# A change to a kernel

A Trainium2 kernel in raw Bass. Each change is traced through the code before it is run; then its result is given, and at the end why.

## The inputs

From the reference program:

~~~python
D_MODEL = 1024
BATCH = 1
SEQ = 512
DEPTH = 2
MLA_HEADS = 8
MLA_NOPE = 64
MLA_ROPE = 32
MLA_V = 64
Q_LORA = 384
KV_LORA = 256
MLA_WIDTH = MLA_HEADS * MLA_V
DIL_PAIRS = ((128, 1), (512, 4), (2048, 16))
DIL_GROUPS = 3
DIL_HEADS = 8
DIL_HD = 64
DIL_WIDTH = DIL_HEADS * DIL_HD
ROT_DIM = DIL_HD // 4
MIX_WIDTH = MLA_WIDTH + DIL_WIDTH
ROPE_THETA = 500000.0
Q_BLOCK = 128
EPS = 1e-6
IN_SPLITS = (Q_LORA, KV_LORA, MLA_ROPE, MLA_WIDTH, 3 * DIL_GROUPS * DIL_WIDTH, DIL_WIDTH)
IN_WIDTH = Q_LORA + KV_LORA + MLA_ROPE + MLA_WIDTH + 3 * DIL_GROUPS * DIL_WIDTH + DIL_WIDTH
DEPTH_2 = 1
CHUNK = 64
N_HEADS = 16
N_KV_HEADS = 4
HEAD_DIM = 64
WINDOW = 128
WINDOW_CHUNKS = WINDOW // CHUNK
N_BUCKETS = 32
MAX_DISTANCE = 128
LRU_WIDTH = D_MODEL
LRU_BLOCKS = 16
LRU_BLOCK = LRU_WIDTH // LRU_BLOCKS
CONV_WIDTH = 4
LRU_C = 8.0
D_FF = 2816
RMS_EPS = 1e-6
Q_W = N_HEADS * HEAD_DIM
KV_W = N_KV_HEADS * HEAD_DIM
IN_W = Q_W + 2 * KV_W + 2 * LRU_WIDTH
N_BRANCHES = 2
def setup_inputs(seed=0):
    out = dict(first_inputs(seed))
    for name, value in second_inputs(seed + 1).items():
        if name != "x":
            out[name + "_2"] = value
    return out
def setup_inputs(seed=0):
    import zlib
    import numpy as np
    out = dict(_drawn_inputs(seed))
    spreads = {}
    factors = {'norm_g': 8.0,
     'q_norm_g': 8.0,
     'kv_norm_g': 8.0,
     'rg_a_b_2': 3.678,
     'attn_sinks_2': 8.0,
     'ffn2_post_g_2': 3.554}
    for name, (base, spread) in spreads.items():
        noise = np.random.default_rng([zlib.crc32(name.encode()), seed]).standard_normal(out[name].shape)
        drawn = base * np.exp(spread * noise) if base else spread * noise
        out[name] = __import__('jax').numpy.asarray(drawn.astype(out[name].dtype))
    for name, factor in factors.items():
        out[name] = (out[name] * factor).astype(out[name].dtype)
    return out
~~~

## The kernel

This version passes the check below. Parts that the changes do not touch are left out, as marked.

~~~python
from contextlib import ExitStack
import numpy as np
import concourse.bass as bass
from concourse import mybir
F32 = mybir.dt.float32
F32R = mybir.dt.float32r
BF16 = mybir.dt.bfloat16
ALU = mybir.AluOpType
ACT = mybir.ActivationFunctionType
AX = mybir.AxisListType
P = 128
S = 512
D = 1024
NT = S // P
KD = D // P
DEPTH = 2
HEADS = 8
NOPE, ROPE, HD = 64, 32, 64
QL, KVL = 384, 256
QT, KT_KV = QL // P, KVL // P
QK_MLA = NOPE + ROPE
GROUPS = 3
CW = 256
# ... lines 24 to 42 left out
NVEC = sum(n for _, n in VECTORS)
FIRST = VECTORS[0][1]
def vec_col(name):
    at = 0
    for n, k in VECTORS:
        if n == name:
            return at
        at += k
    raise KeyError(name)
# ... lines 52 to 55 left out
        self.chunks = []
        self.chunk = {}
        self.acc = {}
        self.nacc = 0
        self.pair = {}
# ... lines 61 to 67 left out
        self.mul, self.hi, self.lo = {}, {}, {}
# ... lines 69 to 71 left out
        self.item_at = {}
# ... lines 73 to 83 left out
        self.pair[key] = 3
# ... lines 85 to 93 left out
        self.pair[key] = pair
# ... lines 95 to 101 left out
        self.pair[key] = 2 + key[1] % 2
# ... lines 103 to 117 left out
        self.chunk[key] = len(self.chunks)
# ... lines 119 to 147 left out
        for it in items:
# ... lines 149 to 165 left out
        self.item_at[name] = (start, len(self.items))
# ... lines 167 to 172 left out
    pl = Plan()
    for k in range(NT):
        pl.aside(("xt", k), "a", 2 + k % 2)
    for L in range(DEPTH):
# ... lines 177 to 228 left out
    for key in RECURRENCE_ORDER:
# ... lines 230 to 276 left out
        key = (f, "fout", p)
        pl.by[key] = "x"
        pl.reuse[f, "w2", p] = pl.last[p]
        pl.last[p] = key
    if f == "f1":
        pl.norm((f, "post"), KD, False)
def build_program(nc, a, out):
    pl = make_plan()
    ctx = ExitStack()
    with ctx:
        def sem(name):
            return ctx.enter_context(nc.semaphore(name))
        at = [(nc.sbuf_base + 63) // 64 * 64]
        def place(name, shape, dt=F32, offset=None):
            size = 4 if dt != BF16 else 2
            for n in shape[1:]:
                size *= n
            if offset is None:
                offset = at[0]
                at[0] += (size + 31) // 32 * 32
            return nc.alloc_sbuf_tensor_at(name, shape, dt, offset=offset)
        X = place("X", [P, KD, S])
        u_at = at[0]
        UH = place("UH", [P, KD, S], F32R)
# ... lines 301 to 306 stand in the diff
        PT = place("PT", [P, 2, 2 * S])
        arena_at = at[0]
        ARENA = place("ARENA", [P, 20480])
        HH = place("HH", [P, 2, 2, S], F32R, offset=arena_at + 22 * 2048)
        HL = place("HL", [P, 2, 2, S], F32R, offset=arena_at + 22 * 2048 + 8192)
        TMP = place("TMP", [P, 2, S])
        sq_at = at[0]
        SQ = place("SQ", [P, 2, S])
        QRH = place("QRH", [P, 2, S], F32R, offset=sq_at)
        RB = place("RB", [P, S])
        IDN = place("IDN", [P, P])
        ONES = place("ONES", [P, P])
        G = place("G", [P, NVEC])
        small_at = at[0]
# ... lines 321 to 342 left out
        def view(first, *shape):
            n = 1
            for s in shape:
                n *= s
            v = ARENA[:, first:first + n]
            if len(shape) == 2:
                v = v.rearrange("p (a b) -> p a b", a=shape[0])
            if len(shape) == 3:
                v = v.rearrange("p (a b c) -> p a b c", a=shape[0], b=shape[1])
            return v
        QK = view(0, 2 * GROUPS, 2, S)
        VD = ARENA[:, 6144:6144 + 3072].rearrange("p (g t c) -> p g t c", g=GROUPS, t=NT)
        VDB = view(14336, NT, CW)
        OUN = view(9216, 4, 2, S)
        CATD = place("CATD", [P, 4, 2, S], F32R, offset=arena_at + 4 * 9216)
        GA = view(13312, NT, S)
        VRES = view(13312, NT, CW)
        GB = view(15360, NT, S)
        RCOS = view(15360, 1, S)
        RSIN = view(15360 + S, 1, S)
        TAB = view(17408, 4, S)
        MASK = place("MASK", [P, 5, 2 * P], BF16, offset=arena_at + 4 * 19456)
        CH = place("CH", [P, 5, S], F32R, offset=arena_at)
        CL = place("CL", [P, 5, S], F32R, offset=arena_at + 5 * 2048)
        RB_CKV = view(10 * S, S)
        KRO = view(11 * S, 1, S)
        C5 = place("C5", [P, 5, S], offset=prob_at)
# ... lines 370 to 375 stand in the diff
        RLB = view(10 * S, 2 * NT, HD)
        ROWS = PR[:, 0, 0:256].rearrange("p (a b) -> p a b", a=2)
        XIN = view(0, NT, D)
        THIRD = view(9216, 2048)
        XT = view(15360, NT, D)
        GROW = view(15360 + NT * D, 2, S)
        HID = view(0, 22, S)
        FT = view(0, KD, S)
        RFIN = view(15360, S)
        XF = place("XF", [P, KD, S], offset=u_at + KD * S * 4)
        LA = view(0, KD, S)
        LV = view(4096, KD, S)
        L2 = view(8192, KD, S)
        QS = view(12288, KD, S)
        K2 = view(16384, KVH, S)
        RGW = view(16384, 2, KD, HD)
# ... lines 392 to 421 left out
        def bank(i, n=1):
            return PS[:, i * S:(i + n) * S]
        def pair(key):
            return bank(2 * pl.pair[key], 2).rearrange("p (a b) -> p a b", a=2)
# ... lines 426 to 434 left out
        bias_out = sem("bias_out")
        bias_in = sem("bias_in")
        rg_in = sem("rg_in")
# ... lines 438 to 443 stand in the diff
        stack_hi = sem("stack_hi")
        stack_lo = sem("stack_lo")
        stack_zero = sem("stack_zero")
        w_hi = sem("w_hi")
        w_split = sem("w_split")
# ... lines 449 to 464 left out
        krope_ready = sem("krope_ready")
# ... lines 466 to 471 left out
        pv_done = sem("pv_done")
# ... lines 473 to 483 left out
        cat_lo = sem("cat_lo")
# ... lines 485 to 566 left out
        def landing(c):
            return sum(32 if key[0] in ("vv", "vw") else 16 for key, *_ in pl.chunks[c % 2 + 2:c + 1:2])
        def staged(c, columns):
            return THIRD[:, 0:columns] if c == 2 else WS[:, c % 2, 0:columns]
        def half_of(t, x):
            return t.rearrange("p (k x n) -> p x k n", k=KD // 2, x=2)[:, x]
        def first_part(t, c, f):
            return slot(t, c, KD, CW)[:, 2 * f:2 * f + 2, :]
        def slot(t, c, kt, n):
            return t[:, c % 2, 0:kt * n].rearrange("p (k n) -> p k n", k=kt)
        def query_cut(t, c):
            of = slot(t, c, QT, 4 * QK_MLA).rearrange("p k (h w) -> p k h w", h=4)
            return of[:, :, :, 0:NOPE], of[:, :, :, NOPE:]
        def query_put(t, c):
# ... lines 581 to 592 stand in the diff
            return slot(t, c, KT_KV, 4 * CW)[:, k, :].rearrange("p (w h n) -> p w h n", h=HEADS, w=2)
        def rows_of(b):
            return slice(b * HD, (b + 1) * HD)
        def by_residue(ap):
# ... lines 597 to 665 left out
        def quarter(i):
            return slice(i * ROPE, (i + 1) * ROPE)
# ... lines 668 to 705 left out
        def _(sp):
            for f in range(4):
# ... lines 708 to 710 left out
                for c in range(2):
                    sp.dma_start(slot(WS, c, KD, CW)[:, 2 * f:2 * f + 2, :],
                                 chunk_source(pl.chunks[c][0])[:, 2 * f:2 * f + 2, :]).then_inc(first_in[f][c], 16)
            for x, src in enumerate(chunk_source(pl.chunks[2][0])):
                sp.dma_start(half_of(THIRD, x), src).then_inc(landed[0], 16)
            at_row = VECTORS[0][1]
            n_dma = 0
            for name, n in VECTORS[1:]:
                src = a[name]
                src = src.rearrange("(k p) -> k p", p=P) if len(src.shape) == 1 else (
# ... lines 721 to 723 left out
                while done < n:
                    r = at_row % P
                    m = min(n - done, P - r)
                    sp.dma_start(ROWS[r:r + m, at_row // P, :], src[done:done + m, :]).then_inc(consts_in, 16)
# ... lines 728 to 731 left out
            def load(c, src):
                key, kt, n, _ = pl.chunks[c]
                sp.wait_ge(w_split, c - 1)
                if key[0] in ("vv", "vw"):
                    for x, of_x in enumerate(src):
                        sp.dma_start(half_of(WS[:, c % 2, :], x), of_x).then_inc(landed[c % 2], 16)
                    return
                sp.dma_start(slot(WS, c, kt, n), src).then_inc(landed[c % 2], 16)
# ... lines 740 to 750 left out
            def load_ffn(f, w1, w3, w2):
                base = pl.chunk[f, "w1", 0]
                def body(i):
                    for b, w in enumerate((w1, w3)):
                        sp.wait_ge(w_split, 2 * i + (base + b - 1))
# ... lines 756 to 785 left out
        def _(pool):
# ... lines 787 to 794 left out
            def split_in(name):
                c0 = pl.chunk[filler_of[name]]
                if name[0] == "mla":
                    pool.wait_ge(pt_dve, pl.item_at[name][0] + 9)
                for c in range(c0 + (1 if name[0] == "mla" else 2), c0 + 3):
                    pool.wait_ge(landed[c % 2], landing(c))
                    pool.wait_ge(acc_ready, pl.acc[pl.chunks[c - 2][3]])
                    pool.wait_ge(w_hi, c)
                    nc.gpsimd.tensor_copy(WH[:, c % 2, :], WS[:, c % 2, :]).then_inc(w_hi, 1)
                    pool.wait_ge(w_hi, c + 1)
                    pool.wait_ge(w_split, c)
                    nc.gpsimd.tensor_tensor(WL[:, c % 2, :], WS[:, c % 2, :], WH[:, c % 2, :].bitcast(F32),
                                            ALU.subtract).then_inc(w_split, 1)
            pool.wait_ge(small_dve, 3)
            pool.dma_start(BSCR, BROW).then_inc(bias_out, 16)
            for L in range(DEPTH):
                for hh in range(2):
                    if hh:
                        split_in(("dil", L, hh))
# ... lines 814 to 817 left out
                    for r in range(NT):
                        of_r = VSCR.rearrange("(i r) c -> r i c", r=NT)[r]
                        pool.dma_start(VD[32 * r:32 * r + 32, 0, 0:3, :], of_r[16:112].rearrange("(b l) c -> l b c", b=3)
                                       ).then_inc(v0_in, 16)
                        for x in range(2):
                            p0 = 64 * x + 16 * r
# ... lines 824 to 829 stand in the diff
                        ins = nc.gpsimd.memset(QRS[quarter(i), 2 * g + 1, :].bitcast(F32), 0.0)
                ins.then_inc(stack_zero, 1)
                split_in(("mla", L))
            pool.wait_ge(fin_done, KD)
# ... lines 834 to 839 left out
            def residual(first, old, c):
                for k in range(2, KD):
                    pool.wait_ge(scaled_ready, first + k + 1)
                    nc.gpsimd.tensor_tensor(X[:, k, :], old[:, k, :], SUMMED[k][:, :], ALU.add).then_inc(x_new, 1)
                part = slice(2 * 512, 3 * 512)
                pool.wait_ge(piece_hi, 3 * (first // KD) + 3)
                nc.gpsimd.tensor_tensor(WL[:, c % 2, part], WS[:, c % 2, part], WH[:, c % 2, part].bitcast(F32),
                                        ALU.subtract).then_inc(piece_lo, 1)
# ... lines 848 to 867 left out
        def _(pe):
# ... lines 869 to 881 left out
            def three_as_split(name, k, parts):
                pe.wait_ge(hi_done, pl.hi[name, k])
# ... lines 884 to 886 left out
                pe.wait_ge(lo_done, pl.lo[name, k])
# ... lines 888 to 890 left out
            def weights(c):
                pe.wait_ge(w_split, c + 1)
            def feature_major(key, tiles=((0, P), (P, P)), new=None, norm=None, between=None, order=range(KD)):
                c = pl.chunk[key]
                take_pair(key)
                weights(c)
                acc = pair(key)
                uh, ul = operand(key)
                for step, k in enumerate(order):
                    if norm:
                        norm_between(norm, k)
                    if between:
                        between(k)
                    if new and new[0] == "cat":
                        pe.wait_ge(cat_lo, pl.val[("mla" if k < 4 else "dil", new[1], k % 4)])
                    parts = [(acc[0:n, m, :], slot(WH, c, KD, CW)[:, k, c0:c0 + n],
                              slot(WL, c, KD, CW)[:, k, c0:c0 + n], uh(k), ul(k), step == 0, step == KD - 1)
                             for m, (c0, n) in enumerate(tiles)]
                    if new and new[0] != "cat":
                        last = three_as_split(new, k, parts)
                        continue
                    for part in parts:
                        last = three(*part)
                last.then_inc(acc_ready, 1)
# ... lines 915 to 936 left out
            def value_half(w, L, hh, part):
# ... lines 938 to 951 left out
                for k in range(KD // 2):
                    for t in (2, 3, 0, 1):
# ... lines 954 to 956 left out
                        row = KD // 2 * part + k
# ... lines 958 to 979 left out
            def norm_between(name, k):
                at_ = 6 if name == ("x", 1) else 5
# ... lines 982 to 1000 left out
            def attention(name, filler):
# ... lines 1002 to 1004 left out
                def scores(n):
# ... lines 1006 to 1013 left out
                    for b, c0, w, q, k, start in score_products(it):
                        acc = bank(2 * pl.pair["item", n] + b)
                        last[b] = nc.tensor.matmul(acc[:, c0:c0 + w], q, k, start=start, stop=True,
                                                   skip_group_check=True)
# ... lines 1018 to 1044 left out
                def values(n):
# ... lines 1046 to 1058 left out
                    for dst, k, v, start, stop in value_products(it):
                        last = nc.tensor.matmul(dst, v, turned_block(n, k), start=start, stop=stop,
                                                skip_group_check=True)
# ... lines 1062 to 1087 left out
            def ffn(f):
# ... lines 1089 to 1098 left out
                def up(i, first, turned=False):
                    for b, w in enumerate(("w1", "w3")):
# ... lines 1101 to 1105 left out
                        pe.wait_ge(w_split, 2 * i + (c0 + b + 1))
# ... lines 1107 to 1182 left out
            nc.tensor.transpose(bank(7)[:, 0:FIRST], ROWS[0:FIRST, 0, :], IDN[0:FIRST, 0:FIRST]).then_inc(small_pe, 1)
# ... lines 1184 to 1195 left out
            def first_step(c, k):
                key = pl.chunks[c][0]
                pe.wait_ge(lo_done, pl.lo[("x", 0), k])
# ... lines 1199 to 1229 left out
            def weights_spread(L, j):
                key = ("wb", L, j)
                if j == 0:
                    results_taken(pl.item_at["dil", L, 1][1])
                else:
                    pe.wait_ge(dve_out, pl.dve_out["wb", L, j - 1])
                pe.wait_ge(wb_ready, 4 * L + j + 1)
                for part in range(2):
                    for t in range(NT):
                        last = nc.tensor.transpose(by_residue(pair(key)[:, part, :])[:, :, 32 * t:32 * t + 32],
                                                   WBT[:, j % 2, NT * part + t, :], IDN[:, :])
                last.then_inc(acc_ready, 1)
            for L in range(DEPTH):
                rest = None
                for hh in range(2):
                    for i, (w, g) in enumerate(DILATED_ORDER[hh]):
# ... lines 1246 to 1254 left out
                        else:
                            feature_major((w, L, hh, g), new=("x", L) if hh == 0 and i == 0 else None,
                                          norm=("x", L) if hh == 0 and i == 1 else None,
                                          between=rest if i == 0 else None)
                    pe.wait_ge(rope_done, pl.rope["k", L, hh, 2])
                    values_of = "vv" if hh else "vw"
                    def gate_beside():
                        pe.wait_ge(act_out, pl.act_out[values_of, L, hh, "two"])
                        feature_major(("gb", L, 1 - hh))
                    rest = attention(("dil", L, hh), gate_beside)
# ... lines 1265 to 1271 stand in the diff
                    if k == 0:
                        norm_sum(("cq", L), QT)
                    if k == 1:
# ... lines 1275 to 1278 left out
                feature_major(("ga", L, 1), between=latent_norms)
                def queries_expanded(c, dst, c0):
                    for k in range(QT):
                        pe.wait_ge(lo_done, pl.lo[("cq", L), k])
                        last = three(dst, slot(WH, c, QT, 4 * QK_MLA)[:, k, c0:c0 + P],
                                     slot(WL, c, QT, 4 * QK_MLA)[:, k, c0:c0 + P],
                                     CH[:, k, :], CL[:, k, :], k == 0, k == QT - 1)
                    return last
                pe.wait_ge(dve_out, pl.dve_out["wb", L, 3])
                for u in range(2):
                    key = ("uq", L, u)
# ... lines 1290 to 1295 stand in the diff
                    for m in range(2):
                        last = queries_expanded(c, pair(key)[:, m, :], m * P)
                    last.then_inc(acc_ready, 1)
                c = pl.chunk["ukv", L]
                weights(c)
                pe.wait_ge(lo_done, pl.lo[("ckv", L), KT_KV - 1])
                kh, kl = (slot(w, c, KT_KV, 4 * CW)[:, :, 0:HEADS * NOPE] for w in (WH, WL))
                for u in range(2):
# ... lines 1304 to 1309 stand in the diff
                            last = three(pair(key)[:, m, :], kh[:, k, heads], kl[:, k, heads],
                                         CH[:, QT + k, :], CL[:, QT + k, :], k == 0, k == KT_KV - 1)
                    last.then_inc(acc_ready, 1)
                vh, vl = (slot(w, c, KT_KV, 4 * CW)[:, :, HEADS * NOPE:] for w in (WH, WL))
# ... lines 1314 to 1328 left out
                pe.wait_ge(krope_lo, L + 1)
# ... lines 1330 to 1382 left out
        def _(act):
# ... lines 1384 to 1388 left out
            def hi_of_chunk(c):
                if c >= len(pl.chunks):
                    return
                _, kt, n, _ = pl.chunks[c]
                act.wait_ge(landed[c % 2], landing(c))
                act.wait_ge(acc_ready, pl.acc[pl.chunks[c - 2][3]])
                if pl.chunks[c][0][0] == "ukv":
                    for k in range(kt):
# ... lines 1397 to 1405 stand in the diff
                nc.scalar.activation(WH[:, c % 2, 0:kt * n], staged(c, kt * n), ACT.Copy).then_inc(w_hi, 1)
            def hi_piece(c, i):
                if i == 0:
                    act.wait_ge(landed[c % 2], landing(c))
                    act.wait_ge(acc_ready, pl.acc[pl.chunks[c - 2][3]])
                part = slice(i * 512, (i + 1) * 512)
                nc.scalar.activation(WH[:, c % 2, part], WS[:, c % 2, part], ACT.Copy
                                     ).then_inc(piece_hi if i < 3 else w_hi, 1)
            def squares(name, src, ks, ready=None):
                for k in ks:
# ... lines 1416 to 1422 left out
                    nc.scalar.activation(SQ[:, (n - 1) % 2, :], src(k), ACT.Square, scale=gain).then_inc(sq_ready, 1)
# ... lines 1424 to 1427 left out
            def hi_and_copy(name, k):
                hi_of_gained(name, k, tile_added(name, k))
                if k >= 2:
                    act.wait_ge(lo_done, pl.lo[name, k - 2])
                nc.scalar.activation(bank(6 + k % 2), X[:, k, :], ACT.Copy, scale=gain_of(name, k)).then_inc(x_up, 1)
            def hi_of_gained(name, k, after):
                act.wait_ge(*after)
                nc.scalar.activation(UH[:, k, :], X[:, k, :], ACT.Copy, scale=gain_of(name, k)).then_inc(hi_done, 1)
# ... lines 1436 to 1441 left out
            def copy_inverse(name):
                act.wait_ge(inv_ready, pl.stat[name])
                dst = RI[:, 0, :] if before_products(name) else norm_tile(name)
                nc.scalar.activation(dst, inverse_rms(name), ACT.Copy).then_inc(inv_copied, 1)
# ... lines 1446 to 1488 left out
            def turned(n):
                act.wait_ge(t_ready, 2 * n + 2)
                if n >= 2:
                    act.wait_ge(pv_done, n - 1)
# ... lines 1493 to 1495 left out
            def result(it):
                act.wait_ge(pv_done, it["n"] + 1)
                dst = OUN[:, it["j"], 1, :] if it["kind"] == "dil" else OSU[:, 2 * it["j"] + 1, :]
                nc.scalar.activation(dst, bank(7), ACT.Copy).then_inc(o_act, 1)
            def hi_of_value(key):
                kind, L, j = key
                if kind == "mla":
                    act.wait_ge(o_dve, pl.items[pl.item_at["mla", L][0] + NT * j + NT - 1]["o_dve"])
                    dst, src = CATM[:, j, 0, :], GA[:, j, :]
                else:
                    act.wait_ge(val_ready, NT * L + j + 1)
                    dst, src = CATD[:, j, 0, :], GB[:, j, :]
                nc.scalar.activation(dst, src, ACT.Copy).then_inc(cat_hi, 1)
# ... lines 1509 to 1515 left out
            def sums_wide(it):
# ... lines 1517 to 1521 left out
                nc.scalar.activation(RLB.rearrange("p (t h) d -> p t h d", h=2),
                                     rl.unsqueeze(3).broadcast_to([P, NT, 2, HD]), ACT.Copy).then_inc(rl_ready, 1)
            def attention(name, filler):
# ... lines 1525 to 1550 left out
                act.wait_ge(w_hi, pl.chunk[filler_of[name]] + 3)
            def ffn(f):
# ... lines 1553 to 1558 left out
                def hi_in_loop(i, b):
# ... lines 1560 to 1562 left out
                    nc.scalar.activation(WH[:, c % 2, :], WS[:, c % 2, :], ACT.Copy).then_inc(w_hi, 1)
                def rows_out(k):
                    act.wait_ge(xt_ready, k + 1)
                    nc.scalar.activation(XT[:, :, k * P:(k + 1) * P], bank(6 + k % 2).rearrange("p (t n) -> p t n", t=NT),
                                         ACT.Copy).then_inc(xt_out, 1)
                def up(i, first, turned=False):
# ... lines 1569 to 1584 left out
                    if turned:
# ... lines 1586 to 1588 left out
                        nc.scalar.activation(GROW, GROW, ACT.Copy, scale=0.5).then_inc(gain_halved, 1)
                    hi_in_loop(i, 1)
                def hidden_hi(i):
# ... lines 1592 to 1594 left out
                    nc.scalar.activation(HH[:, i % 2, :, :], HID[:, 2 * i:2 * i + 2, :], ACT.Copy).then_inc(hh_ready, 1)
# ... lines 1596 to 1618 left out
                for k in range(KD):
                    src = bank(w2_order[k])
# ... lines 1621 to 1629 left out
            nc.scalar.dma_start(IDN[:, :], a["identity"]).then_inc(identity_in, 16)
# ... lines 1631 to 1634 left out
            for L in range(DEPTH):
                if L == 0:
                    act.wait_ge(small_dve, 1)
                    def first_weights_hi(f, c):
                        act.wait_ge(first_in[f][c], 16)
                        nc.scalar.activation(first_part(WH, c, f), first_part(WS, c, f), ACT.Copy
                                             ).then_inc(first_hi if f < 3 else w_hi, 1)
                    for f in range(4):
# ... lines 1643 to 1648 left out
                        act.wait_ge(lo_done, pl.lo[("x", L), 2 * f + 1])
# ... lines 1650 to 1671 left out
                for hh in range(2):
# ... lines 1673 to 1680 left out
                    attention(("dil", L, hh), lambda: None)
# ... lines 1682 to 1687 left out
                    act.wait_ge(dve_out, pl.dve_out[key])
                    nc.scalar.activation(dst[:, :, :], dst[:, :, :], ACT.Silu).then_inc(done, 1)
                gate(("gb", L, 0), GB, gate_b_ready)
# ... lines 1691 to 1698 stand in the diff
                rms(("cq", L), QL)
                rms(("ckv", L), KVL)
                hi_of_chunk(pl.chunk["ga", L, 0] + 2)
                hi_of_value(("dil", L, 3))
                hi_of_products(("cq", L), QT, lambda k: CH[:, k, :])
                hi_of_products(("ckv", L), KT_KV, lambda k: CH[:, QT + k, :])
# ... lines 1705 to 1710 stand in the diff
                    took(key, nc.scalar.activation(QNH[:, 2 * u:2 * u + 2, :], pair(key), ACT.Copy, scale=MLA_SCALE))
                    if u == 0:
                        hi_of_chunk(pl.chunk[key] + 2)
                for u in range(2):
                    key = ("uk", L, u)
                    ready(key)
                    took(key, nc.scalar.activation(KNH[:, 2 * u:2 * u + 2, :], pair(key), ACT.Copy))
                    if u == 0:
                        act.wait_ge(rope_done, pl.rope["ur", L])
                        nc.scalar.activation(QRH[:, :, :], TMP[:, :, :], ACT.Copy, scale=MLA_SCALE
# ... lines 1721 to 1798 left out
            for j in range(8):
# ... lines 1800 to 1807 left out
                if j < 4:
                    act.wait_ge(dve_out, pl.dve_out["catb", j])
                    for k in range(2 * j, 2 * j + 2):
                        nc.scalar.activation(zh(k), OSU[:, k, :], ACT.Copy).then_inc(hi_done, 1)
            for j in range(4):
                for k in range(2 * j, 2 * j + 2):
                    nc.scalar.activation(UH[:, k, :], LA[:, k, :], ACT.Copy).then_inc(hi_done, 1)
                hi_of_chunk(pl.chunk["yb", j] + 2)
            for j in range(4):
                if j == 3:
                    for k in range(KD - 2):
                        act.wait_ge(merged, k // 2 + 1)
                        nc.scalar.activation(zh(k), G0[:, k, :], ACT.Copy).then_inc(hi_done, 1)
                hi_of_chunk(pl.chunk["ya", j] + 2)
            for k in range(KD - 2, KD):
                act.wait_ge(merged, k // 2 + 1)
                nc.scalar.activation(zh(k), G0[:, k, :], ACT.Copy).then_inc(hi_done, 1)
            table(ACT.Sqrt)
            for j in range(3):
                key = ("mo", j)
                ready(key)
                if j == 0:
                    act.wait_ge(lo_done, pl.lo[("merged",), KD - 1])
# ... lines 1831 to 1836 left out
            for m in range(2):
                src = pair(("mo", 3))[:, m, :]
# ... lines 1839 to 1850 left out
        def _(dve):
# ... lines 1852 to 1857 left out
            def lo_of_chunk(c):
                if c >= len(pl.chunks):
                    return
                _, kt, n, _ = pl.chunks[c]
                dve.wait_ge(w_hi, c + 1)
                if pl.chunks[c][0][0] == "ukv":
                    for k in range(kt):
                        ins = tt(halves_apart(WL, c, k), halves_together(WS, c, k), halves_apart(WH, c, k).bitcast(F32),
# ... lines 1866 to 1874 stand in the diff
                tt(WL[:, c % 2, 0:kt * n], staged(c, kt * n), WH[:, c % 2, 0:kt * n].bitcast(F32),
                   ALU.subtract).then_inc(w_split, 1)
            def ready(key):
                dve.wait_ge(acc_ready, pl.acc[key])
            def add_squares(name, k0, kt):
                acc = norm_tile(name)
                for k in range(k0, kt):
# ... lines 1882 to 1885 left out
                    else:
                        dve.wait_ge(sq_added, pl.added[name, k - 1])
                        tt(acc, acc, sq, ALU.add).then_inc(sq_added, 1)
            def inverse(name):
# ... lines 1890 to 1897 left out
                nc.vector.tensor_copy(norm_tile(name).rearrange("p (t q) -> p t q", t=NT),
                                      rc.unsqueeze(2).broadcast_to([P, NT, P])).then_inc(wide_ready, 1)
            def normed(name, kt, src, gain, hi, lo):
                dve.wait_ge(inv_ready, pl.stat[name])
                def mul(k):
                    b = (pl.mul[name, k] - 1) % 2
                    if pl.lo[name, k] > 2:
                        dve.wait_ge(lo_done, pl.lo[name, k] - (2 if k else 1))
                    nc.vector.scalar_tensor_tensor(out=TMP[:, b, :], in0=src(k), scalar=gain(k), in1=inverse_rms(name),
                                                   op0=ALU.mult, op1=ALU.mult).then_inc(mul_ready, 1)
                def low(k):
                    b = (pl.mul[name, k] - 1) % 2
                    dve.wait_ge(hi_done, pl.hi[name, k])
                    tt(lo(k), TMP[:, b, :], hi(k).bitcast(F32), ALU.subtract).then_inc(lo_done, 1)
# ... lines 1912 to 1916 left out
            def lo_of_copy(name, k, n):
                dve.wait_ge(x_up, n + k + 1)
                tt(UL[:, k, :], bank(6 + k % 2), UH[:, k, :].bitcast(F32), ALU.subtract).then_inc(lo_done, 1)
            def lo_of_gained(name, k):
                dve.wait_ge(hi_done, pl.hi[name, k])
# ... lines 1922 to 1924 left out
            def by_rms(key, dst, src=None):
                ready(key)
                src = pair(key) if src is None else src
# ... lines 1928 to 1933 left out
            def rotate(view_, done, at_):
                n = view_.shape[1]
                tmp = SQ[:, 0:n, :]
                if at_ > 1:
                    dve.wait_ge(done, at_ - 1)
# ... lines 1939 to 1941 left out
                tt(view_, view_, tmp, ALU.add).then_inc(done, 1)
# ... lines 1943 to 1945 left out
            def rotated(key):
                ready(key)
                w, L, hh, g = key
                at_ = pl.rope[key]
                if at_ > 1:
                    dve.wait_ge(rope_done, at_ - 1)
                shuffled = mark(nc.vector.stream_shuffle(SQ[:, :, :], pair(key), mask_dil))
                tt(TMP[:, :, :], pair(key), RCOS.broadcast_to([P, 2, S]), ALU.mult).then_inc(dve_out, 1)
# ... lines 1954 to 1957 left out
                if (w, g) != ("q", 0):
                    tt(dst, TMP[:, :, :], SQ[:, :, :], ALU.add).then_inc(rope_done, 1)
# ... lines 1960 to 1987 left out
            def turned(n):
                it = pl.items[n]
                dve.wait_ge(t_ready, 2 * n + 2)
                if n >= 2:
                    dve.wait_ge(pv_done, n - 1)
# ... lines 1993 to 1997 left out
            def result(it):
                n, j = it["n"], it["j"]
                if it["kind"] == "mla":
# ... lines 2001 to 2005 left out
                    dve.wait_ge(pv_done, n + 1)
                    tt(GA[:, j, :], GA[:, j, :], bank(6), ALU.mult).then_inc(o_dve, 1)
                    return
                dve.wait_ge(pv_done, n + 1)
                dst = OUN[:, j, 0, :] if it["kind"] == "dil" else OSU[:, 2 * j, :]
                nc.vector.tensor_copy(dst, bank(6)).then_inc(o_dve, 1)
            def lo_of_value(key):
                kind, L, j = key
                dve.wait_ge(cat_hi, pl.val[key])
                cat, src = (CATM, GA) if kind == "mla" else (CATD, GB)
                tt(cat[:, j, 1, :], src[:, j, :], cat[:, j, 0, :].bitcast(F32), ALU.subtract).then_inc(cat_lo, 1)
            def merge(L, hh):
# ... lines 2018 to 2027 left out
                tt(EW[:, :, :], both, nm, ALU.subtract).then_inc(merge_ready, 1)
# ... lines 2029 to 2102 left out
            def ffn(f, then):
# ... lines 2104 to 2161 left out
                if f == "f2":
# ... lines 2163 to 2175 left out
                    for h in range(2):
                        feats = slice(h * S, (h + 1) * S)
                        dve.wait_ge(row_scaled, 2 * t + h + 1)
                        nc.vector.scalar_tensor_tensor(out=XT[:, t, feats], in0=FT[:, 2 * t + h, :],
                                                       scalar=RC[:, 1, t:t + 1], in1=XT[:, t, feats],
                                                       op0=ALU.mult, op1=ALU.add).then_inc(row_last, 1)
# ... lines 2182 to 2187 left out
            nc.vector.tensor_copy(G[:, 0:FIRST], bank(7)[:, 0:FIRST]).then_inc(small_dve, 1)
# ... lines 2189 to 2224 left out
            for L in range(DEPTH):
                c0 = pl.chunk["q", L, 0, 0]
                if L == 0:
                    def first_weights_lo(f, c):
                        if f < 3:
                            dve.wait_ge(first_hi, 2 * f + c + 1)
                        else:
                            dve.wait_ge(w_hi, c + 1)
                        tt(first_part(WL, c, f), first_part(WS, c, f), first_part(WH, c, f).bitcast(F32),
                           ALU.subtract).then_inc(first_lo if f < 3 else w_split, 1)
                    for f in range(4):
                        first_weights_lo(f, 0)
                        for k in (2 * f, 2 * f + 1):
                            dve.wait_ge(hi_done, pl.hi[("x", L), k])
                            nc.vector.scalar_tensor_tensor(
                                out=UL[:, k, :], in0=pair(("xt", f))[:, k % 2, :], scalar=gain_of(("x", L), k),
                                in1=UH[:, k, :].bitcast(F32), op0=ALU.mult, op1=ALU.subtract).then_inc(lo_done, 1)
# ... lines 2242 to 2273 left out
                for j in range(3):
# ... lines 2275 to 2282 left out
                    else:
# ... lines 2284 to 2286 left out
                        if L:
                            dve.wait_ge(krope_hi, L)
                        link(tt(KRO, pair(key)[:, 1:2, :], RI[:, :, :], ALU.mult))
                        rotate(KRO, krope_ready, L + 1)
                        by_rms(key, C5[:, 4:5, :], pair(key)[:, 0:1, :])
                    lo_of_chunk(pl.chunk["in", L, j] + 2)
                    lo_of_value(("dil", L, j))
# ... lines 2294 to 2300 left out
                lo_of_value(("dil", L, 3))
                normed(("cq", L), QT, lambda k: C5[:, k, :], lambda k: col("q_norm_g", QT * L + k),
                       lambda k: CH[:, k, :], lambda k: CL[:, k, :])
                normed(("ckv", L), KT_KV, lambda k: C5[:, QT + k, :], lambda k: col("kv_norm_g", KT_KV * L + k),
# ... lines 2305 to 2314 stand in the diff
                    nc.vector.scalar_tensor_tensor(
                        out=QNL[:, 2 * u:2 * u + 2, :], in0=pair(key), scalar=MLA_SCALE,
# ... lines 2317 to 2322 stand in the diff
                shuffled = mark(nc.vector.stream_shuffle(SQ[:, :, :], pair(key), mask_mla))
                tt(TMP[:, :, :], pair(key), TAB[:, 2:3, :].broadcast_to([P, 2, S]), ALU.mult).then_inc(dve_out, 1)
                dve.wait_ge(dve_step, shuffled)
                link(tt(SQ[:, :, :], SQ[:, :, :], TAB[:, 3:4, :].broadcast_to([P, 2, S]), ALU.mult))
                dve.wait_ge(dve_out, pl.dve_out[key])
                tt(TMP[:, :, :], TMP[:, :, :], SQ[:, :, :], ALU.add).then_inc(rope_done, 1)
# ... lines 2329 to 2332 left out
                def low_keys(u):
                    key = ("uk", L, u)
                    dve.wait_ge(act_out, pl.act_out[key])
                    tt(KNL[:, 2 * u:2 * u + 2, :], pair(key), KNH[:, 2 * u:2 * u + 2, :].bitcast(F32), ALU.subtract
# ... lines 2337 to 2339 left out
                for j in range(4):
                    key = ("wo", L, j)
                    ready(key)
                    tt(X[:, 2 * j:2 * j + 2, :], X[:, 2 * j:2 * j + 2, :], pair(key), ALU.add).then_inc(dve_out, 1)
# ... lines 2344 to 2362 left out
            def split_lo(name, ks, src, use):
                for k in ks:
                    dve.wait_ge(hi_done, pl.hi[name, k])
                    tt(operand(use)[1](k), src(k), operand(use)[0](k).bitcast(F32), ALU.subtract).then_inc(lo_done, 1)
# ... lines 2367 to 2411 left out
            for i in range(KD):
# ... lines 2413 to 2416 left out
                nc.vector.scalar_tensor_tensor(out=L2[:, i, :], in0=SQ[:, i % 2, :], scalar=1.0, in1=TMP[:, i % 2, :],
                                               op0=ALU.add, op1=ALU.mult).then_inc(lru_2, 1)
# ... lines 2419 to 2554 left out
~~~

## The check

Each version is built for the chip and then run in the instruction-level simulator with its race detector on. The run must end, and the outputs must be finite and agree with the reference within bounds. A version can fail by a data race, a semaphore race, a deadlock, NaN or inf, wrong values, a read of memory that it has not written, or a refusal by the build. The simulator fills memory that was never written with NaN and refuses most reads of bytes that still belong to an earlier tile.

## Change 1, to the kernel above

~~~diff
--- before.py
+++ after.py
@@ -301,6 +301,7 @@
         UL = place("UL", [P, KD, S], F32R)
         WS = place("WS", [P, 2, 2048])
         WH = place("WH", [P, 2, 2048], F32R)
+        wl_at = at[0]
         WL = place("WL", [P, 2, 2048], F32R)
         prob_at = at[0]
         PR = place("PR", [P, 2, 2 * S])
@@ -370,6 +371,8 @@
         QNH, QNL, KNH, KNL = (place(name, [P, HEADS // 2, S], F32R, offset=u_at + i * HEADS // 2 * S * 4)
                               for i, name in enumerate(("QNH", "QNL", "KNH", "KNL")))
         KRS = place("KRS", [P, S], F32R, offset=arena_at + 4 * 8192)
+        SEL = view(8704, NT, ROPE)
+        KRW = place("KRW", [P, 2, 2048], offset=wl_at)
         QRS = place("QRS", [P, 4, S], F32R, offset=arena_at + 4 * 15360)
         VM = view(6144, NT, S)
         CATM = place("CATM", [P, 4, 2, S], F32R, offset=arena_at)
@@ -438,6 +441,9 @@
         keys_in = sem("keys_in")
         landed = [sem("landed0"), sem("landed1")]
         const_ok = sem("const_ok")
+        sel_ready = sem("sel_ready")
+        sel_step = sem("sel_step")
+        krope_sum = sem("krope_sum")
         krope_hi = sem("krope_hi")
         krope_lo = sem("krope_lo")
         qrope_hi = sem("qrope_hi")
@@ -581,12 +587,10 @@
             of = slot(t, c, QT, 4 * QK_MLA)
             return (of[:, :, 0:4 * NOPE].rearrange("p k (h w) -> p k h w", h=4),
                     of[:, :, 4 * NOPE:].rearrange("p k (h w) -> p k h w", h=4))
+        def last_latents(t, c):
+            return slot(t, c, KD, CW)[:, :, 0:P]
         def key_rope(t, c):
-            of = slot(t, c, KD, CW)
-            return (of[:, :, 0:P + ROPE], of[:, :, P + ROPE:].rearrange("p k (n w) -> p k n w", n=3))
-        def key_rope_once(t, c):
-            of = slot(t, c, KD, CW)
-            return (of[:, :, 0:P + ROPE], of[:, :, P:P + ROPE].unsqueeze(2).broadcast_to([P, KD, 3, ROPE]))
+            return slot(t, c, KD, CW)[:, :, P:P + ROPE]
         def halves_together(t, c, k):
             return slot(t, c, KT_KV, 4 * CW)[:, k, :].rearrange("p (h w n) -> p w h n", h=HEADS, w=2)
         def halves_apart(t, c, k):
@@ -824,6 +828,17 @@
                             pool.dma_start(VD[p0:p0 + 16, 0, 3, :], of_r[112 * x:112 * x + 16]).then_inc(v0_in, 16)
                     pool.wait_ge(v0_in, 16 * 12 * (L + 1))
                     split_in(("dil", L, hh))
+                pool.wait_ge(pv_done, pl.item_at["dil", L, 1][1])
+                for n in range(1, NT):
+                    at_ = 3 * L + n
+                    if n > 1:
+                        pool.wait_ge(sel_step, at_ - 1)
+                    nc.gpsimd.tensor_tensor(SEL[:, 0, :], IDN[:, 0:ROPE] if n == 1 else SEL[:, 0, :],
+                                            IDN[:, n * ROPE:(n + 1) * ROPE], ALU.add).then_inc(sel_step, 1)
+                pool.wait_ge(sel_step, 3 * (L + 1))
+                nc.gpsimd.tensor_copy(SEL[:, 1:NT, :], SEL[:, 0:1, :].broadcast_to([P, NT - 1, ROPE])
+                                      ).then_inc(sel_ready, 1)
+                pool.wait_ge(sel_ready, L + 1)
                 pool.wait_ge(cat_lo, pl.val["dil", L, 3])
                 for i in (1, 3):
                     for g in range(2):
@@ -1265,7 +1280,16 @@
                 feature_major(("in", L, 0), between=rest)
                 weights_spread(L, 0)
                 feature_major(("in", L, 1), between=lambda k: weights_spread(L, 1) if k == 5 else None)
-                feature_major(("in", L, 2), between=lambda k: weights_spread(L, 2) if k == 2 else None)
+                def key_rope_parts(k):
+                    if k == 1:
+                        key = ("in", L, 2)
+                        of_k = key_rope(KRW, pl.chunk[key])
+                        for row in range(KD):
+                            nc.tensor.matmul(pair(key)[quarter(row % NT), 1, :], of_k[:, row, :], X[:, row, :],
+                                             start=row < NT, stop=row >= NT, skip_group_check=True)
+                    if k == 2:
+                        weights_spread(L, 2)
+                feature_major(("in", L, 2), tiles=((0, P),), between=key_rope_parts)
                 weights_spread(L, 3)
                 feature_major(("ga", L, 0))
                 def latent_norms(k):
@@ -1290,6 +1314,11 @@
                     c = pl.chunk[key]
                     weights(c)
                     last = queries_expanded(c, pair(("ur", L))[:, u, :], 4 * NOPE)
+                    if u == 0:
+                        pe.wait_ge(sel_ready, L + 1)
+                        pe.wait_ge(krope_ready, L + 1)
+                        nc.tensor.matmul(bank(4), SEL.rearrange("p n w -> p (n w)"), KRO[:, 0, :], start=True,
+                                         stop=True, skip_group_check=True).then_inc(krope_sum, 1)
                     if u == 1:
                         last.then_inc(acc_ready, 1)
                     take_pair(key)
@@ -1304,6 +1333,8 @@
                     key = ("uk", L, u)
                     if u == 0:
                         take_pair(key)
+                    else:
+                        pe.wait_ge(krope_lo, L + 1)
                     for m in range(2):
                         heads = slice((2 * u + m) * P, (2 * u + m + 1) * P)
                         for k in range(KT_KV):
@@ -1397,9 +1428,11 @@
                         ins = nc.scalar.activation(halves_apart(WH, c, k), halves_together(WS, c, k), ACT.Copy)
                     ins.then_inc(w_hi, 1)
                     return
-                if pl.chunks[c][0][0] == "uq" or pl.chunks[c][0][0:3:2] == ("in", 2):
-                    put, cut = (query_put, query_cut) if pl.chunks[c][0][0] == "uq" else (key_rope, key_rope_once)
-                    for dst, src in zip(put(WH, c), cut(WS, c)):
+                if pl.chunks[c][0][0:3:2] == ("in", 2):
+                    nc.scalar.activation(last_latents(WH, c), last_latents(WS, c), ACT.Copy).then_inc(w_hi, 1)
+                    return
+                if pl.chunks[c][0][0] == "uq":
+                    for dst, src in zip(query_put(WH, c), query_cut(WS, c)):
                         ins = nc.scalar.activation(dst, src, ACT.Copy)
                     ins.then_inc(w_hi, 1)
                     return
@@ -1691,8 +1724,6 @@
                 for j in range(3):
                     hi_of_chunk(pl.chunk["in", L, j] + 2)
                     hi_of_value(("dil", L, j))
-                act.wait_ge(krope_ready, L + 1)
-                nc.scalar.activation(KRS[:, :], KRO[:, 0, :], ACT.Copy).then_inc(krope_hi, 1)
                 table(ACT.Sqrt)
                 squares(("cq", L), lambda k: C5[:, k, :], range(QT), lambda k: (dve_out, pl.dve_out["in", L, 2]))
                 squares(("ckv", L), lambda k: C5[:, QT + k, :], range(KT_KV))
@@ -1705,6 +1736,8 @@
                 hi_of_chunk(pl.chunk["ga", L, 1] + 2)
                 gate(("ga", L, 1), GA, gate_a_ready)
                 table(ACT.Exp)
+                act.wait_ge(krope_sum, L + 1)
+                nc.scalar.activation(KRS[:, :], bank(4), ACT.Copy).then_inc(krope_hi, 1)
                 for u in range(2):
                     key = ("uq", L, u)
                     ready(key)
@@ -1866,9 +1899,15 @@
                                  ALU.subtract)
                     ins.then_inc(w_split, 1)
                     return
-                if pl.chunks[c][0][0] == "uq" or pl.chunks[c][0][0:3:2] == ("in", 2):
-                    put, cut = (query_put, query_cut) if pl.chunks[c][0][0] == "uq" else (key_rope, key_rope_once)
-                    for lo, src, hi in zip(put(WL, c), cut(WS, c), put(WH, c)):
+                if pl.chunks[c][0][0:3:2] == ("in", 2):
+                    g = vec_col("norm_g") + KD * pl.chunks[c][0][1]
+                    tt(key_rope(KRW, c), key_rope(WS, c), G[:, g:g + KD].unsqueeze(2).broadcast_to([P, KD, ROPE]),
+                       ALU.mult)
+                    tt(last_latents(WL, c), last_latents(WS, c), last_latents(WH, c).bitcast(F32), ALU.subtract
+                       ).then_inc(w_split, 1)
+                    return
+                if pl.chunks[c][0][0] == "uq":
+                    for lo, src, hi in zip(query_put(WL, c), query_cut(WS, c), query_put(WH, c)):
                         ins = tt(lo, src, hi.bitcast(F32), ALU.subtract)
                     ins.then_inc(w_split, 1)
                     return
@@ -2305,10 +2344,6 @@
                        lambda k: CH[:, QT + k, :], lambda k: CL[:, QT + k, :])
                 by_rms(("ga", L, 1), GA[:, 2:4, :])
                 lo_of_chunk(pl.chunk["ga", L, 1] + 2)
-                dve.wait_ge(krope_hi, L + 1)
-                for i in (1, 3):
-                    ins = tt(KRS[quarter(i), :], KRO[quarter(i), 0, :], KRS[quarter(i), :].bitcast(F32), ALU.subtract)
-                ins.then_inc(krope_lo, 1)
                 def low_queries(u):
                     key = ("uq", L, u)
                     dve.wait_ge(act_out, pl.act_out[key])
@@ -2317,6 +2352,10 @@
                         in1=QNH[:, 2 * u:2 * u + 2, :].bitcast(F32), op0=ALU.mult, op1=ALU.subtract
                         ).then_inc(dve_out, 1)
                 low_queries(0)
+                dve.wait_ge(krope_hi, L + 1)
+                for i in (1, 3):
+                    ins = tt(KRS[quarter(i), :], bank(4)[quarter(i), :], KRS[quarter(i), :].bitcast(F32), ALU.subtract)
+                ins.then_inc(krope_lo, 1)
                 lo_of_chunk(pl.chunk["uq", L, 0] + 2)
                 key = ("ur", L)
                 ready(key)
~~~

### Trace

1. Hunks in order.
   - `wl_at`, `KRW`: an F32 alias of WL's bytes. `SEL = view(8704, NT, ROPE)`: arena words 8704 to 8831.
   - New semaphores `sel_ready`, `sel_step`, `krope_sum`.
   - `key_rope` becomes columns 128:160 of each row; `last_latents` is columns 0:128.
   - Pool builds SEL from IDN after the dilated products.
   - PE: eight matmuls KRW by X into the four quarters of the second bank of `("in", L, 2)`; `tiles=((0, P),)` for the rest.
   - PE: SEL by KRO into bank 4, incrementing `krope_sum`; `uk` u=1 waits for `krope_lo`.
   - ACT and DVE: the split of chunk `in` 2 changes.
   - ACT: the KRS copy moves behind the gate and reads bank 4. DVE: the low part moves behind `low_queries(0)`.

2. SEL's bytes. VD covers words 6144 to 9215, KRS 8192 to 8703, VM 6144 to 8191, and CATD starts at 9216. SEL lies inside VD only. Does VD still have readers when Pool writes? Pool first waits `pv_done` for `pl.item_at["dil", L, 1][1]`, the number of items at the end of the second dilated half. `result` waits `pv_done` for n+1 per item, so that value means that every dilated product is complete. Pool's own VD DMAs end at `v0_in`, waited for by Pool itself. In layer 1 the same wait puts the new SEL write behind layer 0's SEL matmul, since PE matmuls complete in program order.

3. SEL's steps. L=0: n=1 writes IDN[:, 0:32]+IDN[:, 32:64], `sel_step` 1; n=2 waits 1, gives 2; n=3 waits 2, gives 3; the copy waits 3. L=1: at_ = 4, 5, 6, with waits 4 and 5, then 6. The copy gives `sel_ready` L+1. So SEL[p, n, w] is 1 where p mod 32 is w. Both inputs are SBUF, which GpSimd may read. IDN's arrival precedes through `small_dve`, as Pool waits `small_dve, 3` after PE has transposed with IDN.

4. Who writes KRW before the PE reads it? Chunk `in` 2 is taken by `hi_of_chunk(pl.chunk["in", L, 0] + 2)` and DVE's matching `lo_of_chunk`. Pool's `split_in` for `("dil", L, 1)` takes only c0+2; with `gb`, `in` 0, `in` 1 in sequence that is `in` 1, which fits the ACT loop's start. DVE writes KRW columns 128:160, then WL columns 0:128 with the `w_split` increment. The queue is strict FIFO, and the Trainium skill's VectorE page says that the next op does not start until the pipe empties, when it is held. The page warns that this is not a data-visibility fence for a same-engine read; here the second op reads WS and WH, not KRW, and PE waits on the increment of the later instruction, whose writes come later in the same stream. Columns never overlap.

5. Is the old slot content still being read? DVE waits `w_hi` c+1, and ACT waited `acc_ready` of chunk c-2 first. The next user of the slot waits `acc_ready` of `in` 2, incremented by the last k=7 matmul, after the k=1 key matmuls. No reuse precedes the reads.

6. Values. UH+UL is X times the gain before the inverse rms, and `tt(KRO, ..., RI[:, :, :], ALU.mult)` applies the rms later. KRW = weight times G[:, g:g+8] with g moved by 8·L: `pl.chunks[c][0][1]` is L. Row 0 goes to quarter 0 with start, row 3 to quarter 3 with start, row 4 to quarter 0 with stop, row 7 to quarter 3 with stop. Each quarter thus holds two of the eight partial products. `start` clears bits per bank and 32-partition quadrant, by the skill's PSUM page, so the four groups do not disturb each other, and bank m=0 is separate. Output start 96 is listed as a column-tile position. The rotation is linear and works within each quarter, so SEL's sum over four quarters gives the rotated key four times over. Both operands are fp32 in each new matmul; N is 512, one bank.

7. X is read raw by PE. Its layer 0 writer is left out; for layer 1, layer 0's `wo` adds precede `hi_done`, which PE waits for. The later `wo` add into X waits for an `acc_ready` that follows these matmuls on PE.

8. Removed ACT wait on `krope_ready`. Did it protect SQ, which `rotate` uses as tmp while `squares` writes it? `squares(("cq", L), ...)` still waits `dve_out["in", L, 2]`, and `by_rms(key, C5[:, 4:5, :], ...)`, which produces it, stands after `rotate` on DVE. That covers SQ. KRO's rewrite in layer 1 waits `krope_hi` L; that comes after `krope_sum`, so after PE's read of KRO.

9. Bank 4. At u=0 PE has waited `dve_out["wb", L, 3]` and all of `lo_done` for `cq`. Could an earlier user of bank 4 still be active? The `wb` spread follows `results_taken`, so it fits banks 6 and 7, and `ur` behind it. `norm_between` shows at_ 5 or 6. Which banks the `cq` and `ckv` inverses occupy is in left-out lines; if `ckv` sat in bank 4, DVE's reads could collide, because `lo_done` of `ckv` is waited for only before `ukv`. The printed lines do not show this. `uk` 1 has no `take_pair` and now waits `krope_lo`, which fits pair 2, banks 4 and 5, being its destination.

10. Readers of bank 4: ACT waits `krope_sum` L+1 and copies to KRS; DVE waits `krope_hi` L+1, reads bank 4 quarters 1 and 3 and increments `krope_lo`. ACT and DVE are therefore never in the bank together, and PE's next write waits `krope_lo`. The DVE op has one PSUM input and one SBUF input on the same quadrant. KRS's words are behind the dilated products through PE order.

11. Could these waits form a cycle? PE's sum needs `sel_ready` (Pool, dilated products only), `krope_ready` (DVE at `in` 2) and the `uq` 0 chunk, whose split precedes. ACT waits `krope_sum` after `hi_of_chunk(ga 1 + 2)` and the gate; the gate needs `by_rms(("ga", L, 1))`, which DVE does before `low_queries(0)`. DVE's `low_queries(0)` needs ACT's `uq` 0 copy, after the KRS copy, which needs only the sum. PE reaches `uq` 0 directly after the sum. `krope_lo` then precedes any DVE wait on `ur`, so `uk` 1 is reached. The chain runs forward.

12. Weighing: no printed line gives a fault. The riskiest new access is the bank 4 product: on its reader side `pe.wait_ge(krope_lo, L + 1)` closes it, and on the earlier side the `ckv` inverse's bank stays unseen. The forecast is a pass, with a PSUM race as the next likeliest result.

Verdict before the run: it passes the check (chance of passing: 71 in 100).

### Result

The version passed the check. It also gave the right result on a Trainium2 chip.

## Why change 1 passed

A near version failed with a data race:

~~~text
RaceCondition: Serialization hazard (Pool instruction with Q7 core 2 writing SBUF partitions 32-47 then Pool instruction with Q7 core 0 writing SBUF partitions 32-47): the earlier instruction is Pool instruction #34 and engine Pool is only synchronized with Pool instructions through #33 when the current instruction issues; two Q7 cores both reading, or both writing, the same 16 SBUF partitions at the same time can corrupt data and hang the Pool engine (seen on trn2 hardware). Make the Pool engine wait for the earlier instruction's completion before it issues the current one.
Earlier instruction:
[cut]
~~~

From that version to this one:

~~~diff
--- before.py
+++ after.py
@@ -839,4 +839,5 @@
                 nc.gpsimd.tensor_copy(SEL[:, 1:NT, :], SEL[:, 0:1, :].broadcast_to([P, NT - 1, ROPE])
                                       ).then_inc(sel_ready, 1)
+                pool.wait_ge(sel_ready, L + 1)
                 pool.wait_ge(cat_lo, pl.val["dil", L, 3])
                 for i in (1, 3):
~~~

The easiest place to break was Pool's step from building SEL to clearing QRS. `nc.gpsimd.tensor_copy(SEL[:, 1:NT, :], ...)` starts at partition 0, so core 2 writes 32-47. The next Pool compute is the `memset` on `QRS[quarter(i), ...]` with i=1. It starts at partition 32, so its core 0 also writes 32-47, at other addresses. The deciding rule comes from the message: Pool must wait for the earlier instruction's completion before two cores write the same 16 partitions. The Trainium skill's GPSIMD page likewise says that consecutive Pool instructions are no barrier between cores.

`pool.wait_ge(sel_ready, L + 1)` closes this. The near version lacks it. Its message fits: #34 is the copy, whose increment is all that the added line waits for, and synchronization through #33 fits `pool.wait_ge(sel_step, 3 * (L + 1))`, which covers the adds but not the copy. The remaining `cat_lo` wait cannot cover the copy: PE waits for `sel_ready` only in the later `uq` block, so nothing before `cat_lo` for `("dil", L, 3)` depends on it.

The memsets stood in the kernel before the change. There the preceding Pool write was the `in` 1 split, whose `w_split` PE awaited in `weights(c)` before the products leading towards that `cat_lo`; part of that chain is left out.

The trace in hindsight. The forecast was right, but the trace never tested the copy against the memset: step 3 follows Pool's waits only to "then 6" and step 1 omits Pool's own `sel_ready` wait. Steps 10 and 11 carried the pass.

Step 2 is false in "SEL lies inside VD only": words 8704 to 8831 also lie in HID (0 to 11263) and L2 (8192 to 12287). Step 11 is false in "dilated products only": before SEL, Pool also passes the `v0_in` waits and `split_in`.

Step 9 guessed banks 6 and 7 for the spread, and the pair of `uk` 1, from left-out lines. The passes show no collision on bank 4 in those runs; they do not show which bank the `ckv` inverse uses.

To carry over. When a Pool instruction is added in front of one with a different start partition, map both to cores from their own starts.
